# A change to a kernel

A Trainium2 kernel in raw Bass. Each change is traced through the code before it is run; then its result is given, and at the end why.

## The inputs

From the reference program:

~~~python
D_MODEL = 1024
BATCH = 1
SEQ = 256
DEPTH = 2
N_A = DEPTH // 2
N_B = DEPTH - N_A
HEAD_DIM = 64
MIX_WIDTH = D_MODEL
MEM_HEADS = 4
MEM_WIDTH = MEM_HEADS * HEAD_DIM
MEM_LEN = 256
CONV_CH = MIX_WIDTH - MEM_WIDTH
CONV_K = 3
NSA_HEADS = CONV_CH // HEAD_DIM
NSA_KV_GROUPS = 2
NSA_HPG = NSA_HEADS // NSA_KV_GROUPS
N_BRANCH = 3
NSA_Q_WIDTH = NSA_HEADS * HEAD_DIM
NSA_GATE_WIDTH = NSA_HEADS * N_BRANCH
CMP_LEN = 32
CMP_STRIDE = 16
CMP_HIDDEN = 256
SEL_BLOCK = 64
SEL_TOPK = 16
N_LOCAL_SEL = 2
WINDOW = 512
Q_BLOCK = 128
REL_BUCKETS = 32
REL_MAX_DIST = 1024
FF_DIM = 4 * D_MODEL
EPS = 1e-6
NEG = -1e30
FORCE_SCORE = 1e4
DEPTH_2 = 1
CHUNK = 64
NORM_EPS = 1e-6
RWKV_HEAD = 64
RWKV_WIDTH = D_MODEL
RWKV_HEADS = RWKV_WIDTH // RWKV_HEAD
DECAY_LORA = 64
AAA_LORA = 64
GATE_LORA = 128
RWKV_GN_EPS = 64e-5
RWKV_SPLITS = (RWKV_WIDTH, 2 * RWKV_WIDTH, 3 * RWKV_WIDTH, 3 * RWKV_WIDTH + DECAY_LORA, 3 * RWKV_WIDTH + DECAY_LORA + AAA_LORA)
SSD_WIDTH = 2 * D_MODEL
def setup_inputs(seed=0):
    out = dict(first_inputs(seed))
    for name, value in second_inputs(seed + 1).items():
        if name != "x":
            out[name + "_2"] = value
    return out
def setup_inputs(seed=0):
    import zlib
    import numpy as np
    out = dict(_drawn_inputs(seed))
    spreads = {}
    factors = {'b_q_gain': 5.214,
     'k_gain': 3.906,
     'mem_norm': 4.303,
     'mem_q_gain': 8.0,
     'mem_k_gain': 4.683,
     'b_gate_2': 3.558,
     'rwkv_w_decay_2': 4.713,
     'rwkv_k_k_2': 8.729,
     'rwkv_ln_g_2': 5.847,
     'rwkv_ln_b_2': 8.0,
     'ssd_norm_g_2': 3.428,
     'b_router_group_2': 38.469,
     'b_router_expert_2': 42.945,
     'cmp_pos': 2.811,
     'rwkv_r_k_2': 4.353,
     'ffn_norm_g_2': 4.361}
    for name, (base, spread) in spreads.items():
        noise = np.random.default_rng([zlib.crc32(name.encode()), seed]).standard_normal(out[name].shape)
        drawn = base * np.exp(spread * noise) if base else spread * noise
        out[name] = jnp.asarray(drawn.astype(out[name].dtype))
    for name, factor in factors.items():
        out[name] = (out[name] * factor).astype(out[name].dtype)
    return out
~~~

## The kernel

This version passes the check below. Parts that the changes do not touch are left out, as marked.

~~~python
from contextlib import ExitStack, contextmanager
import numpy as np
import concourse.bass as bass
from concourse import mybir
F32 = mybir.dt.float32
F32R = mybir.dt.float32r
BF16 = mybir.dt.bfloat16
I32 = mybir.dt.int32
ALU = mybir.AluOpType
ACT = mybir.ActivationFunctionType
AX = mybir.AxisListType
P = 128
S = 256
NT = S // P
D = 1024
KD = D // P
# ... lines 17 to 35 left out
CT = 64
CH = S // CT
R_COLS = 3 * RW + 2 * LORA + P
SW = 2048
SH = SW // HD
SG = 4
# ... lines 42 to 55 left out
def constants():
# ... lines 57 to 59 left out
    parts["minus_half"] = np.full((P, 32), -0.5)
# ... lines 61 to 95 left out
def three(pe, dst, left, right, start, stop):
    inside = not (start or stop)
    pe.matmul(dst, left[0], right[0], start=start, stop=False, skip_group_check=inside)
    pe.matmul(dst, left[0], right[1], start=False, stop=False, skip_group_check=inside)
    return pe.matmul(dst, left[1], right[0], start=False, stop=stop, skip_group_check=inside)
class Turning:
    def __init__(self, x, bank, ident, part, gain, turned, led, left):
        self.x, self.bank, self.ident, self.part, self.gain = x, bank, ident, part, gain
# ... lines 104 to 134 left out
        _, kc, cols = self.src[n]
# ... lines 136 to 141 left out
        before = [u for u in range(n - RING, -1, -RING) if self.src[u] is not None][:1]
        assert not before or before[0] < end
        if before and before[0] in self.done:
# ... lines 145 to 152 left out
def program(nc, a, out, at, dumps=()):
    with ExitStack() as ctx:
# ... lines 155 to 161 left out
        def sem(name):
            used.append(nc.alloc_semaphore(name=f"{name}_{len(seen)}_{len(used)}"))
# ... lines 164 to 177 left out
        ps = ctx.enter_context(nc.psum_tensor("ps", [P, 8, 512], F32))
# ... lines 179 to 246 left out
        def keep_warm(pe, n, bank=7):
# ... lines 248 to 250 left out
        def stage(name, n_jobs, produce, consume, on_vector=lambda j: j % 2 == 0, uses=(), loads=(), ahead=0):
            full, free_v, free_a = sem(name + "_full"), sem(name + "_free_v"), sem(name + "_free_a")
# ... lines 253 to 257 left out
            with meeting() as block:
                @block.tensor
                def _(pe):
                    for j in range(n_jobs):
# ... lines 262 to 264 left out
                        produce(pe, j, bank(j)).then_inc(full, 1)
                    for u, j in dict(uses).items():
                        stream.done[u] = (full, j + 1)
                @block.vector
                def _(dve):
                    chain = Chain(dve, chain_v)
                    for j in range(n_jobs):
                        if on_vector(j):
                            dve.wait_ge(full, j + 1)
                            consume(dve, j, bank(j), chain, True).then_inc(free_v, 1)
                @block.scalar
                def _(act):
                    chain = Chain(act, chain_a)
                    for j in range(n_jobs):
                        if not on_vector(j):
                            act.wait_ge(full, j + 1)
# ... lines 281 to 289 left out
        def split_stage(name, units, consume, src, pair=None, depth=3, on_vector=lambda j: j % 2 == 0, loads=(),
                        act_then=None, dve_then=None, on_pool=None, early=None, ahead=0, warm_after=0, turning=None):
            full, used, free_v, free_a = (sem(f"{name}_{s}") for s in ("full", "used", "free_v", "free_a"))
            w_hi, w_lo, h_hi, h_lo = (sem(f"{name}_{s}") for s in ("w_hi", "w_lo", "h_hi", "h_lo"))
# ... lines 294 to 301 left out
            whole = [], []
            n_full = n_used = 0
            for _, _, products in units:
                n_used += 1
                whole[1].append((used, n_used))
                done = [p[0] for p in products if p[6]]
                whole[0].append(done)
                n_full += len(done)
                n_used += not done
                whole[1].append((full, n_full) if done else (used, n_used))
            with ExitStack() as on:
# ... lines 313 to 317 left out
                def piece(n):
                    u = units[n // 2][0]
                    raw = stream.view(u)[:, (n % 2) * half_chunks:(n % 2 + 1) * half_chunks, :]
                    cols = stream.src[u][2]
                    return raw, [p[:, n % depth, 0:half_chunks * cols].rearrange("p (k c) -> p k c", c=cols)
                                 for p in w_split]
# ... lines 324 to 327 left out
                def programme(split_w, split_h, empty, later=None, split_next=None, turn=None):
                    for n in range(min(depth, n_pieces)):
                        for s in steps(n):
                            if own and n < len(groups):
                                split_h(n, s)
                            split_w(n, s)
# ... lines 334 to 336 left out
                    for n in range(len(units)):
                        for p in (2 * n + depth, 2 * n + 1 + depth):
                            if p < n_pieces:
                                split_w(p, slice(0, half_chunks))
# ... lines 341 to 344 left out
                        for j in whole[0][n]:
                            empty(j)
                        if later:
                            for j in whole[0][n - 1] if n else ():
                                later(j)
                    if later:
                        for j in whole[0][-1]:
                            later(j)
                with meeting() as block:
# ... lines 354 to 358 left out
                    def _(pe):
                        keep_warm(pe, 8)
                        for n, (u, first_chunk, products) in enumerate(units):
                            for half in range(2):
                                _, w = piece(2 * n + half)
                                for step, (job, kind, c0, width, t, first, last) in \
                                        [(s, p) for s in steps(2 * n + half) for p in products]:
                                    if job == products[0][0]:
                                        pe.wait_ge(w_lo, after(2 * n + half, step))
                                        if own:
                                            g = groups.index(first_chunk + half * half_chunks)
                                            pe.wait_ge(h_lo, after(g, step))
# ... lines 371 to 373 left out
                                    for k in range(step.start, step.stop):
# ... lines 375 to 378 left out
                                        if kind == "feature":
                                            mm = three(pe, bank(job)[:, 0:S], wk, [p[:, c, :] for p in pair],
                                                       start=begin, stop=end)
                                        else:
                                            mm = three(pe, bank(job)[:, 0:width],
                                                       [p[:, c, t * P:(t + 1) * P] for p in pair], wk,
                                                       start=begin, stop=end)
                                    if last and half == 1:
                                        mm.then_inc(full, 1)
# ... lines 388 to 396 left out
                    def _(act):
                        chain = Chain(act, chain_a)
                        def split_w(n, s):
                            u = units[n // 2][0]
                            act.wait_ge(stream.sems[u % RING], stream.need[u])
                            if n >= depth:
                                act.wait_ge(*whole[1][n - depth])
                            raw, w = piece(n)
                            act.activation(w[0][:, s, :], raw[:, s, :], ACT.Copy).then_inc(w_hi, 1)
# ... lines 406 to 408 left out
                        def empty(j):
                            if not on_vector(j):
                                act.wait_ge(full, j + 1)
# ... lines 412 to 420 left out
                        programme(split_w, split_h, empty, split_next=split_next,
                                  turn=turning and (lambda: turning.scalar(act)))
                    @block.vector
                    def _(dve):
                        chain = Chain(dve, chain_v)
                        def split_w(n, s):
                            dve.wait_ge(w_hi, after(n, s))
                            raw, w = piece(n)
                            dve.tensor_tensor(w[1][:, s, :], raw[:, s, :], w[0][:, s, :].bitcast(F32), ALU.subtract)\
                                .then_inc(w_lo, 1)
                        def split_h(g, s):
                            dve.wait_ge(h_hi, after(g, s))
                            c = slice(groups[g] + s.start, groups[g] + s.stop)
                            dve.tensor_tensor(pair[1][:, c, :], src[:, c, :], pair[0][:, c, :].bitcast(F32),
                                              ALU.subtract).then_inc(h_lo, 1)
                        def empty(j):
                            if on_vector(j):
                                dve.wait_ge(full, j + 1)
# ... lines 439 to 447 left out
                        programme(split_w, split_h, empty, later if dve_then else None, split_next,
                                  turning and (lambda: turning.vector(dve)))
                    @block.sync
                    def _(sp):
                        for dst, source in loads:
                            sp.dma_start(dst, source).then_inc(loaded, 16)
                        for n, (u, _, _) in enumerate(units):
                            stream.done[u] = (w_lo, 2 * (n + 1) + 2)
# ... lines 456 to 510 left out
        for name, _, n in gain_rows:
# ... lines 512 to 526 left out
        rows_landed = ctx.enter_context(nc.semaphore("rows_landed"))
        def opening(mem, rows, table, hb, kn, kv, sq, st):
            squared, diag, stat = sb("open_squared", [P, NT, D], on=opened), \
                sb("open_diag", [P, 2, NT, P], on=opened), sb("open_stat", [P, 2, 2, NT], on=opened)
# ... lines 531 to 537 left out
            full, kv_v, kv_a, k_squares, k_sums, k_added, k_roots, k_scaled, k_made, k_turned = \
                (sem("open_" + s) for s in ("full", "kv_v", "kv_a", "k_squares", "k_sums", "k_added", "k_roots",
# ... lines 540 to 545 left out
            with meeting() as block:
# ... lines 547 to 568 left out
                def _(sp):
# ... lines 570 to 572 left out
                    for l in range(2):
                        stream.done[u0 + l] = (full, NT * (l + 1))
# ... lines 575 to 591 left out
                def _(act):
# ... lines 593 to 607 left out
                    for l in range(2):
                        act.wait_ge(full, NT * l + 2)
# ... lines 610 to 620 left out
                def _(dve):
# ... lines 622 to 644 left out
                    def take_kv(l):
                        dve.wait_ge(full, NT * l + 1)
# ... lines 647 to 683 left out
                def _(pe):
                    def turn_rows(i, bank, c0):
                        pe.transpose(ps[:, bank, c0:c0 + P], rows[:, i, :], ident).then_inc(rows_turned, 1)
                    def project_memory(j):
# ... lines 688 to 690 left out
                        token_tile(pe, u0 + l, 0, 2 * MW, t, ps[:, j]).then_inc(full, 1)
# ... lines 692 to 1094 left out
        def mlp(layer, h_near, h_far, w_first):
# ... lines 1096 to 1104 left out
            ups, rest, rect, squared, hid_hi, hid_lo, downs, closed, w_hi, w_lo = \
                (sem(f"mlp{layer}_{s}") for s in ("ups", "rest", "summed", "squared", "hid_hi", "hid_lo", "downs",
                                                  "closed", "w_hi", "w_lo"))
            nm = UC // P
            nb = nm // 2
            with ExitStack() as on:
# ... lines 1111 to 1131 left out
                with meeting() as block:
                    @block.tensor
                    def _(pe):
                        def unit_products(i, b, first=False):
                            w = [[piece_slot(p, b * pieces + half) for p in w_split] for half in range(2)]
                            pe.wait_ge(w_lo, i * (body * pieces) + (b * pieces + 2))
                            for m0 in range(0, nm, 2):
                                for m, k in [(m0 + m, 4 * half + k) for half in range(2) for m in range(2)
                                             for k in range(4)]:
                                    if first and k == 4 and m == 0:
                                        pe.wait_ge(turning.left, KD // 2)
                                    hi, lo = (p[:, k % 4, m * P:(m + 1) * P] for p in w[k // 4])
                                    if k:
                                        pe.matmul(ps[:, m, 0:S], lo, h_part(k)[:, 0:S], start=False, stop=False,
                                                  skip_group_check=True)
                                    mm = pe.matmul(ps[:, m], hi, h_part(k), start=(k == 0),
                                                   stop=(k == KD - 1), skip_group_check=True)
                                    if not k:
                                        pe.matmul(ps[:, m, 0:S], lo, h_part(k)[:, 0:S], start=False, stop=False,
                                                  skip_group_check=True)
                                mm.then_inc(ups, 1)
                            for half in range(2):
                                j = b * pieces + 2 + half
                                w = [piece_slot(p, j) for p in w_split]
                                pe.wait_ge(w_lo, i * (body * pieces) + (j + 1))
                                pe.wait_ge(hid_lo, i * (body * nb) + (b * nb + half + 1))
                                for k in range(2):
                                    f = 2 * half + k
                                    for t in range(NT):
                                        for h in range(2):
                                            mm = three(pe, acc(t, h), [p[:, f, t * P:(t + 1) * P] for p in hid],
                                                       [p[:, k, h * UC:(h + 1) * UC] for p in w],
                                                       start=first and f == 0, stop=False)
                                mm.then_inc(downs, 1)
                        turning.tensor(pe)
                        for b in range(body):
                            unit_products(0, b, first=b == 0)
                        with pe.Fori(1, trips) as i:
                            for b in range(body):
                                unit_products(i, b)
                        close_sums(pe, closed)
                    @block.scalar
                    def _(act):
# ... lines 1175 to 1183 left out
                        def turn(i, b, last=False):
                            for m in range(nb):
                                done = i * (body * nb) + (b * nb + m + 1)
# ... lines 1187 to 1210 left out
                    def _(dve):
                        def split(i, j):
                            jj = j % (body * pieces)
                            dve.wait_ge(w_hi, i * (body * pieces) + (j + 1))
                            dve.tensor_tensor(piece_slot(w_split[1], jj), raw_piece(jj),
                                              piece_slot(w_split[0], jj).bitcast(F32), ALU.subtract).then_inc(w_lo, 1)
                        def turn(i, b, last=False):
                            for m in range(nb):
                                done = i * (body * nb) + (b * nb + m + 1)
# ... lines 1220 to 1231 left out
                        dve.tensor_copy(begun[:, 1:2], c_("noughts")[0:1, 0:1]).then_inc(w_lo, 2)
# ... lines 1233 to 1251 left out
                    def _(sp):
                        stream.prefetch(sp, u0)
                        with sp.Fori(0, trips - 1) as i:
                            for n in range(RING):
                                sp.wait_ge(w_lo, i * (body * pieces) + 2 * (n + 1))
                                sp.dma_start(stream.view(u0 + n), (up_v, down_v)[n % 2][i + 1, n // 2])\
                                    .then_inc(stream.sems[n], 16)
                        for n in range(RING):
                            stream.done[u0 + n_units - RING + n] = (w_lo, (trips - 1) * body * pieces + 2 * (n + 1))
# ... lines 1261 to 1724 left out
        def rwkv_prepare(on, lora, r, k, v, w_da, w_g, qr, bh, kh, kk, carry, bonus, gate):
# ... lines 1726 to 1732 left out
            (kk_made, opened, squared, up, up_out, lengths, rooted, inverted, spread, khat, centred, exps, chain_v,
             chain_p) = (sem("rw_" + n) for n in ("kk_made", "opened", "squared", "up", "up_out", "lengths", "rooted",
# ... lines 1735 to 1748 left out
            with meeting() as block:
                @block.tensor
                def _(pe):
                    keep_warm(pe, 9)
                    pe.wait_ge(opened, 1)
# ... lines 1754 to 1800 left out
                def _(act):
                    act.activation(lora[0:LORA, 0, :], lora[0:LORA, 0, :], ACT.Tanh).then_inc(opened, 1)
# ... lines 1803 to 1835 left out
                def _(dve):
# ... lines 1837 to 1847 left out
                    whole = sums[:, :, CT - 1].rearrange("p (c n) -> p c n", n=CH)
                    chain(dve.tensor_tensor(carry[:, :, :], mids, whole, ALU.subtract))
# ... lines 1850 to 1887 left out
        def rwkv_chunks(on, v, r, k, gate, bonus, qr, bh, kh, kk, carry):
# ... lines 1889 to 1944 left out
            def products(pe, g, p, s):
                bank = lambda b: ps[:, 4 * p + b].rearrange("p (u n) -> p u n", n=CT)
                last = s == n_steps - 1
                for u in range(per):
                    i = g * per + u
                    for hp in range(2):
# ... lines 1951 to 1953 left out
                        elif s % 2:
# ... lines 1955 to 2020 left out
            def sequence(pe, n, s, p):
                for c in range(own * p, own * (p + 1)):
# ... lines 2023 to 2025 left out
                    for hp in range(2):
# ... lines 2027 to 2031 left out
                        elif s == 1:
# ... lines 2033 to 2054 left out
            with meeting() as block:
# ... lines 2056 to 2072 left out
                def _(dve):
                    chain = Chain(dve, work)
                    wide = lambda z: z.unsqueeze(2).broadcast_to([P, RC, HD])
                    def step(n, s, p):
# ... lines 2077 to 2080 left out
                        elif s == 1:
# ... lines 2082 to 2085 left out
                            by_head = lambda z: z.rearrange("p (c f) -> p c f", c=own)
                            last = dve.tensor_tensor(by_head(states[:, (n + 1) % 2, p, :]), by_head(src),
                                                     carry[:, own * p:own * (p + 1), n:n + 1]
                                                     .broadcast_to([P, own, HD]), ALU.mult)
                        last.then_inc(seq_taken, 1)
                    def centre(n):
                        dve.wait_ge(y_out, 2 * n + 2)
                        chain(dve.tensor_reduce(st[:, 0], y[:, n], AX.X, ALU.add))
                        chain(dve.tensor_scalar(st[:, 0], st[:, 0], 1.0 / HD, None, ALU.mult))
                        dve.tensor_tensor(y[:, n], y[:, n], wide(st[:, 0]), ALU.subtract).then_inc(centred, 1)
                    def spread(n):
                        dve.wait_ge(squared, n + 1)
                        chain(dve.tensor_reduce(st[:, 1], sq, AX.X, ALU.add))
                        dve.tensor_scalar(st[:, 1], st[:, 1], 1.0 / HD, GN_EPS, ALU.mult, ALU.add).then_inc(spun, 1)
                    def finish(n):
                        dve.wait_ge(rooted, n + 1)
                        chain(dve.reciprocal(st[:, 0], st[:, 2]))
                        chain(dve.tensor_tensor(y[:, n], y[:, n], wide(st[:, 0]), ALU.mult))
                        chain(dve.tensor_tensor(y[:, n], y[:, n], gate[:, n], ALU.mult))
                        chain(dve.tensor_tensor(y[:, n], y[:, n], extra[:, n], ALU.add))
                    for n in range(CH):
                        for s in range(3):
                            for p in range(2):
                                if (n, s, p) in at_step:
                                    step(n, s, p)
                            if n:
                                (centre, spread, finish)[s](n - 1)
                    for part in (centre, spread, finish):
                        part(CH - 1)
                @block.scalar
                def _(act):
                    def outcome(n):
                        for p in range(2):
                            act.wait_ge(y_made, 2 * n + p + 1)
                            act.activation(y[:, n, own * p:own * (p + 1), :],
                                           ps[:, 4 * p + 3, 0:UC // 2].rearrange("p (c f) -> p c f", c=own), ACT.Copy)\
                                .then_inc(y_out, 1)
                    def spread(n):
                        act.wait_ge(centred, n + 1)
                        if n:
                            act.wait_ge(spun, n)
                        act.activation(sq, y[:, n], ACT.Square).then_inc(squared, 1)
                        act.wait_ge(spun, n + 1)
                        act.activation(st[:, 2], st[:, 1], ACT.Sqrt).then_inc(rooted, 1)
                    for n in range(CH):
                        outcome(n)
                        spread(n)
        def ssd(keep):
            HG = SH // SG
            GW = SW // SG
            with ExitStack() as on:
                bc = sb("ssd_bc", [P, 2 * SG, S], on=on)
                xs = sb("ssd_x", [P, NT, SW], on=on)
                dt_tok = sb("ssd_dt_tok", [P, 2, NT, SH], on=on)
                u0, ud = unit["xbc"], unit["dt"]
                with ExitStack() as on2:
                    dts = sb("ssd_dt", [SH, 6, S], on=on2)
                    xT = sb("ssd_xT", [P, SW // P, S], on=on2)
                    nx, nb = SW // P, 2 * SG
# ... lines 2145 to 2151 stand in the diff
                        (sem("dt_" + s) for s in ("full", "in", "work", "acted", "made", "turned", "taken", "row_out"))
                    w_hi, w_lo, h_hi, h_lo = (sem("xbc_" + s) for s in ("w_hi", "w_lo", "h_hi", "h_lo"))
                    h_pair = [sb("xbc_h_" + s, [P, KD, S], F32R, on=on2) for s in ("hi", "lo")]
                    w_pair = [sb("xbc_w_" + s, [P, 2, KD * S], F32R, on=on2) for s in ("hi", "lo")]
                    def piece(n):
                        raw = stream.view(u0 + n // 2)[:, :, (n % 2) * S:(n % 2 + 1) * S]
                        return raw, [w[:, n % 2, :].rearrange("p (k c) -> p k c", c=S) for w in w_pair]
                    whole = slice(0, KD)
                    begun = [slice(0, KD // 2), slice(KD // 2, KD)]
                    z_, e_, u_, d_, l_, out_ = (dts[:, i, :] for i in range(6))
# ... lines 2162 to 2181 stand in the diff
                                for t in range(NT):
                                    if i4:
                                        pe.wait_ge(xs_out, 2 * i4 + t - 1)
                                    for i in range(4):
                                        mm = pe.transpose(ps[:, 6 + t, i * P:(i + 1) * P],
                                                          xT[:, i4 * 4 + i, t * P:(t + 1) * P], ident)
# ... lines 2188 to 2197 stand in the diff
                                for t in range(NT):
                                    lo = (i * NT + t) * SH
                                    mm = pe.transpose(ps[:, 6, lo:lo + SH], src[:, t * P:(t + 1) * P], ident[0:SH, 0:SH])
                            mm.then_inc(dt_turned, 1)
                            pe.wait_ge(xs_out, nx // 2)
                            keep_warm(pe, 24)
                        @block.scalar
                        def _(act):
                            def split_w(n, s):
                                if n < 2:
# ... lines 2208 to 2214 stand in the diff
                                act.activation(h_pair[0][:, s, :], hT[:, s, :], ACT.Copy).then_inc(h_hi, 1)
# ... lines 2216 to 2231 stand in the diff
                                    act.activation(xs[:, t, i4 * 512:(i4 + 1) * 512], ps[:, 6 + t], ACT.Copy)\
                                        .then_inc(xs_out, 1)
                            act.wait_ge(dt_in, 1)
                            act.activation(e_, z_, ACT.Abs).then_inc(acted, 1)
                            act.wait_ge(acted, 1)
                            act.activation(e_, e_, ACT.Exp, scale=-1.0).then_inc(acted, 1)
# ... lines 2238 to 2258 stand in the diff
                            dve.tensor_scalar(z_, ps[0:SH, 7, 0:S], ssd_cols[:, 0:1], None, ALU.add).then_inc(dt_in, 1)
                            def split_w(n, s):
                                dve.wait_ge(w_hi, n + 2 if s.stop == KD else 1)
                                raw, w = piece(n)
                                dve.tensor_tensor(w[1][:, s, :], raw[:, s, :], w[0][:, s, :].bitcast(F32), ALU.subtract)\
                                    .then_inc(w_lo, 1)
                            for i, s in enumerate(begun):
                                dve.wait_ge(h_hi, i + 1)
                                dve.tensor_tensor(h_pair[1][:, s, :], hT[:, s, :], h_pair[0][:, s, :].bitcast(F32),
                                                  ALU.subtract).then_inc(h_lo, 1)
                                split_w(0, s)
                            split_w(1, whole)
                            taps = Chain(dve, tap_chain)
                            def other_taps(j):
                                dve.wait_ge(raw_out, j + 1)
                                d = part(j)
                                for tap in (2, 1, 0):
                                    back = 3 - tap
                                    last = dve.scalar_tensor_tensor(d[:, back:], raws[:, j % n_raw, 0:S - back],
                                                                    col("ssd_conv_w", tap * (nx + nb) + j), d[:, back:],
                                                                    ALU.mult, ALU.add)
                                    if tap:
                                        taps(last)
                                last.then_inc(tapped, 1)
                            def widths():
                                chain = Chain(dve, work)
                                dve.wait_ge(acted, 3)
                                chain(dve.tensor_scalar(u_, e_, 1.0, None, ALU.add))
                                chain(dve.tensor_scalar(d_, u_, -1.0, None, ALU.add))
                                chain(dve.tensor_scalar(out_, d_, 0.0, None, ALU.is_equal))
                                chain(dve.tensor_tensor(out_, out_, e_, ALU.mult))
                                chain(dve.tensor_scalar(d_, d_, 1e-30, None, ALU.max))
                                dve.wait_ge(acted, 4)
                                chain(dve.reciprocal(u_, d_))
                                chain(dve.tensor_tensor(e_, e_, u_, ALU.mult))
                                chain(dve.tensor_tensor(e_, e_, l_, ALU.mult))
                                chain(dve.tensor_tensor(e_, e_, out_, ALU.add))
                                chain(dve.tensor_scalar(z_, z_, 0.0, None, ALU.max))
                                chain(dve.tensor_tensor(z_, z_, e_, ALU.add))
                                chain(dve.tensor_scalar(d_, z_, ssd_cols[:, 2:3], -1.0, ALU.mult, ALU.mult))
# ... lines 2299 to 2313 stand in the diff
                        @block.sync
                        def _(sp):
                            stream.done[ud] = (dt_full, 1)
                            for n in range(6):
                                stream.done[u0 + n] = (w_lo, 2 * (n + 1) + 1)
                            stream.prefetch(sp, u0 + 3)
                            sp.wait_ge(dt_made, 1)
                            sp.dma_start(acs_row, u_).then_inc(row_out, 16)
                            stream.prefetch(sp, u0 + 6)
                            sp.wait_ge(row_out, 16)
                uz = unit["z"]
                assert GW == UC and HG * 2 == NT * KD
                HH = HG // 2
                n_gc = GW // P
                y_pair = [sb("ybT_" + s, [P, SW // P, S], F32R, on=keep, side="right") for s in ("hi", "lo")]
                u_out = sb("ssd_u", [P, 2, NT, GW], on=on)
                acs = sb("ssd_acs", [P, 2, HH, S], on=on)
                cb = sb("ssd_cb", [P, SG, 3 * P], on=on)
                xdt = sb("ssd_xdt", [P, 2, NT, GW], on=on)
                seg = sb("ssd_seg", [P, 2, 3 * P], on=on)
                dec = sb("ssd_dec", [P, 2, 3 * P], on=on)
                mix = sb("ssd_mix", [P, 2, 3 * P], on=on)
                xd = sb("ssd_xd", [P, 2, GW], on=on)
                junk = sb("ssd_junk", [P, NT, GW], on=on)
                st = sb("ssd_st", [P, 2, SG, NT], on=on)
                cb_made, cb_taken, rows_in, segs, decs, mixes, xdts, given, finished, chain_sem = \
                    (sem("ssd_" + s) for s in ("cb_made", "cb_taken", "rows_in", "segs", "decs", "mixes", "xdts",
                                               "given", "finished", "chain"))
                rows_in2, z_made, z_opened = sem("ssd_rows_in2"), sem("z_made"), sem("z_opened")
                sums, means, roots, normed, y_turned, y_hi, y_lo = \
                    (sem("sn_" + s) for s in ("sums", "means", "roots", "normed", "turned", "hi", "lo"))
                z_bank = lambda g, t: ps[:, 2 * (g % 2) + t]
                y_bank = lambda g, half: z_bank(g, 1 if g + 2 < SG else 1 - half)
                incl = c_("strict_incl")[:, P:]
                per_head = lambda z: z.rearrange("p (h d) -> p h d", d=HD)
                wide = lambda z: z.unsqueeze(2).broadcast_to([P, HG, HD])
                with meeting() as block:
                    @block.sync
                    def _(sp):
                        for q in range(2 * SG):
                            if q >= 2:
                                sp.wait_ge(segs, (q - 1) * HH)
                            sp.dma_start(acs[:, q % 2, :, :], bass.AP(acs_row.tensor, q * HH * S, [[0, P], [1, HH * S]])
                                         .rearrange("p (h s) -> p h s", h=HH)).then_inc((rows_in, rows_in2)[q % 2], 16)
                        for g in range(SG):
                            stream.done[uz + g] = (z_made, NT * (g + 1))
                        stream.prefetch(sp, uz + SG)
                    @block.tensor
                    def _(pe):
                        def turn_y(g, half):
                            pe.wait_ge(normed, NT * (g + 1))
                            pe.wait_ge(z_opened, NT * (g + 1))
                            if half:
                                pe.wait_ge(y_lo, 2 * g + 1)
                            for c in range(2):
                                for t in range(NT):
                                    mm = pe.transpose(y_bank(g, half)[:, c * S + t * P:c * S + (t + 1) * P],
                                                      u_out[:, g % 2, t, (2 * half + c) * P:(2 * half + c + 1) * P],
                                                      ident)
                            mm.then_inc(y_turned, 1)
# ... lines 2374 to 2408 left out
                    def _(act):
                        def open_z(g, t):
# ... lines 2411 to 2413 left out
                            act.activation(u_out[:, g % 2, t, :], z_bank(g, t), ACT.Silu).then_inc(z_opened, 1)
# ... lines 2415 to 2743 left out
        def experts_stage(h_tok, rank_col, more, landed_more, gate_parts, eye, rows_stored, final_row, final_landed,
# ... lines 2745 to 2753 left out
            with ExitStack() as on:
# ... lines 2755 to 2773 left out
                names = ("selected", "gathered", "h_in", "grown", "grown_out", "turned", "opened", "hid_ready",
                         "lowered", "y_out", "y_rest", "spread_made", "spread_ready", "closed")
                (selected, gathered, h_in, grown, grown_out, turned, opened, hid_ready, lowered, y_out, y_rest,
# ... lines 2777 to 2790 left out
                with meeting() as block:
# ... lines 2792 to 2853 left out
                    def _(act):
                        load_flag("act", act)
                        def expert(i, b):
# ... lines 2857 to 2859 left out
                            act.activation(opened_sb[:, :, :], turned_gate, ACT.Silu).then_inc(opened, 1)
# ... lines 2861 to 2871 left out
                    def _(dve):
# ... lines 2873 to 2893 left out
                        def expert(i, b, last=False):
                            if not last:
                                select(i, b + 1)
                            dve.wait_ge(opened, i * body + (b + 1))
# ... lines 2898 to 2977 left out
        def late_experts(flags, row, landed_row, stored):
# ... lines 2979 to 2983 left out
            grown, opened, hid_ready, downs, weighed, rows_landed = \
                (sem("late_" + s) for s in ("grown", "opened", "hidden", "downs", "weighed", "rows_landed"))
            landed = [sem(f"late_landed_{s}") for s in range(RING)]
            nm = DE // P
            nb = nm // 2
# ... lines 2989 to 2991 left out
            with ExitStack() as on:
# ... lines 2993 to 3001 left out
                with nc.Block() as block:
                    @block.tensor
                    def _(pe):
                        with pe.If(flags["pe"] > 0):
# ... lines 3006 to 3009 left out
                            with pe.Fori(0, trips) as i:
                                for b in range(body):
# ... lines 3012 to 3025 left out
                                    for f in range(nm):
                                        if f % 2 == 0:
                                            pe.wait_ge(hid_ready, i * (body * nb) + (b * nb + f // 2 + 1))
# ... lines 3029 to 3036 left out
                    def _(act):
                        with act.If(flags["act"] > 0):
                            with act.Fori(0, trips) as i:
                                for b in range(body):
                                    for m in range(nb):
                                        act.wait_ge(grown, i * (body * 2 * nb) + (b * 2 * nb + m + 1))
                                        act.activation(both(act_, m), ps[:, m], ACT.Silu).then_inc(opened, 1)
# ... lines 3044 to 3050 left out
                    def _(dve):
                        with dve.If(flags["dve"] > 0):
                            dve.wait_ge(rows_landed, 16)
                            with dve.Fori(0, trips) as i:
                                rows_i = gates[:, bass.ds(i * body, body), :]
                                for b in range(body):
                                    for m in range(nb):
                                        dve.wait_ge(opened, i * (body * nb) + (b * nb + m + 1))
# ... lines 3059 to 3061 left out
                                        dve.wait_ge(weighed, i * (body * nb) + (b * nb + m + 1))
                                        dve.wait_ge(grown, i * (body * 2 * nb) + (b * 2 * nb + nb + m + 1))
# ... lines 3064 to 3080 left out
                    def _(sp):
                        def load(n, i):
# ... lines 3083 to 3085 left out
                            else:
# ... lines 3087 to 3090 left out
                                else:
                                    sp.wait_ge(grown, j * (body * 2 * nb) + (b * 2 * nb + (kind + 1) * nb))
# ... lines 3093 to 3116 left out
        with ExitStack() as on:
            kn = sb("mem_kn", [P, 2, NT, MW], on=on)
            with ExitStack() as opened:
                opening(sb("mem", [P, NT, D], on=opened), sb("rows", [P, 3, P], on=opened),
                        sb("table", [NBK + 1, NH], on=opened), sb("dist_rows", [NH, 512], on=opened), kn,
                        sb("mem_kv", [P, 2, NT, 2 * MW], on=opened), sb("mem_sq", [P, 2, NT, MW], on=opened),
                        sb("mem_st", [P, 2, 2, NT, MH], on=opened))
# ... lines 3124 to 3202 left out
~~~

## The check

Each version is built for the chip and then run in the instruction-level simulator with its race detector on. The run must end, and the outputs must be finite and agree with the reference within bounds. A version can fail by a data race, a semaphore race, a deadlock, NaN or inf, wrong values, a read of memory that it has not written, or a refusal by the build. The simulator fills memory that was never written with NaN and refuses most reads of bytes that still belong to an earlier tile. The race detector takes semaphore waits and drains, with what follows from them, as order. Queue order serves between TensorE's matmuls and transposes, except in the row-tile case below; on another engine it does not order a compute instruction's write after an earlier compute instruction's read, whatever the distance. It also counts as data races, when nothing orders them, two engines on one PSUM bank and 32-partition quadrant, reads included; two matmuls from different row tiles of one tiling mode into one bank and quadrant; and two Pool instructions in which different Q7 cores both read or both write the same 16 partitions, the cores being counted from each operand's start partition. A wait on an engine's compute instruction covers its earlier compute instructions. Most reads of SBUF or PSUM bytes last written under another tensor's name are refused, padding included.

## Change 1, to the kernel above

~~~diff
--- before.py
+++ after.py
@@ -2145,7 +2145,7 @@
                     n_raw = 3
                     raws = sb("ssd_raw", [P, n_raw, S], on=on2)
                     part = lambda j: xT[:, j, :] if j < nx else bc[:, j - nx, :]
-                    chunk_bank = lambda j: ps[:, (j // 2) % 6, (j % 2) * S:(j % 2 + 1) * S]
+                    chunk_bank = lambda j: ps[:, j % 6, 0:S]
                     full, raw_out, tapped, tap_chain, opened, x_turned, xs_out = \
                         (sem("xbc_" + s) for s in ("full", "raw_out", "tapped", "tap_chain", "opened", "x_turned", "xs_out"))
                     dt_full, dt_in, work, acted, dt_made, dt_turned, dt_taken, row_out = \
@@ -2162,20 +2162,19 @@
                     with meeting() as block:
                         @block.tensor
                         def _(pe):
-                            def unit_products(unit_n):
-                                for n in (2 * unit_n, 2 * unit_n + 1):
-                                    if n >= 6:
-                                        pe.wait_ge(raw_out, 2 * (n - 5))
-                                    _, w = piece(n)
-                                    for i in range(2):
-                                        for k in range(KD):
-                                            if n == 0 and i == 0 and k in (0, KD // 2):
-                                                pe.wait_ge(h_lo, 1 + k // (KD // 2))
-                                                pe.wait_ge(w_lo, 1 + k // (KD // 2))
-                                            elif n and i == 0 and k == 0:
-                                                pe.wait_ge(w_lo, n + 2)
-                                            mm = three(pe, chunk_bank(2 * n + i), [p[:, k, i * P:(i + 1) * P] for p in w],
-                                                       [p[:, k, :] for p in h_pair], start=(k == 0), stop=(k == KD - 1))
+                            def piece_products(n):
+                                if n >= 3:
+                                    pe.wait_ge(raw_out, 2 * (n - 2))
+                                _, w = piece(n)
+                                for i in range(2):
+                                    for k in range(KD):
+                                        if n == 0 and i == 0 and k in (0, KD // 2):
+                                            pe.wait_ge(h_lo, 1 + k // (KD // 2))
+                                            pe.wait_ge(w_lo, 1 + k // (KD // 2))
+                                        elif n and i == 0 and k == 0:
+                                            pe.wait_ge(w_lo, n + 2)
+                                        mm = three(pe, chunk_bank(2 * n + i), [p[:, k, i * P:(i + 1) * P] for p in w],
+                                                   [p[:, k, :] for p in h_pair], start=(k == 0), stop=(k == KD - 1))
                                     mm.then_inc(full, 1)
                             def turn_x(i4):
                                 pe.wait_ge(opened, 4 * i4 + 4)
@@ -2188,10 +2187,10 @@
                                     mm.then_inc(x_turned, 1)
                             stream.arrived(pe, ud)
                             feature_chunk(pe, ud, 0, SH, ps[0:SH, 7, 0:S]).then_inc(dt_full, 1)
-                            for n in range(6):
-                                unit_products(n)
-                                if 1 <= n <= nx // 4:
-                                    turn_x(n - 1)
+                            for n in range((nx + nb) // 2):
+                                piece_products(n)
+                                if n >= 4 and n % 2 == 0:
+                                    turn_x(n // 2 - 2)
                             pe.wait_ge(dt_made, 1)
                             pe.wait_ge(xs_out, nx // 2 - 1)
                             for i, src in enumerate((z_, u_)):
@@ -2208,7 +2207,7 @@
                                     act.wait_ge(stream.sems[u0 % RING], stream.need[u0])
                                 else:
                                     act.wait_ge(stream.sems[(u0 + n // 2) % RING], stream.need[u0 + n // 2])
-                                    act.wait_ge(full, n - 1)
+                                    act.wait_ge(full, 2 * (n - 1))
                                 raw, w = piece(n)
                                 act.activation(w[0][:, s, :], raw[:, s, :], ACT.Copy).then_inc(w_hi, 1)
                             for s in begun:
@@ -2216,16 +2215,15 @@
                                 split_w(0, s)
                             split_w(1, whole)
                             def first_tap(j):
-                                act.wait_ge(full, j // 2 + 1)
+                                act.wait_ge(full, j + 1)
                                 if j >= n_raw:
                                     act.wait_ge(tapped, j - n_raw + 1)
                                 act.activation(part(j), chunk_bank(j), ACT.Identity, bias=col("ssd_conv_b", j),
                                                scale=col("ssd_conv_w", 3 * (nx + nb) + j))
                                 act.activation(raws[:, j % n_raw, :], chunk_bank(j), ACT.Copy).then_inc(raw_out, 1)
-                            def open_unit(n):
-                                for j in range(4 * n, 4 * n + 4):
-                                    act.wait_ge(tapped, j + 1)
-                                    act.activation(part(j), part(j), ACT.Silu).then_inc(opened, 1)
+                            def open_chunk(j):
+                                act.wait_ge(tapped, j + 1)
+                                act.activation(part(j), part(j), ACT.Silu).then_inc(opened, 1)
                             def take_x(i4):
                                 for t in range(NT):
                                     act.wait_ge(x_turned, 2 * i4 + t + 1)
@@ -2238,21 +2236,17 @@
                             act.activation(ssd_cols[:, 2:3], ssd_cols[:, 1:2], ACT.Exp).then_inc(acted, 1)
                             act.wait_ge(work, 1)
                             act.activation(l_, u_, ACT.Ln).then_inc(acted, 1)
-                            for n in range(6):
-                                if n:
-                                    for j in range(4 * n - 4, 4 * n):
-                                        first_tap(j)
-                                if n + 1 < 6:
-                                    split_w(2 * n + 2, whole)
-                                if n:
-                                    open_unit(n - 1)
-                                if 2 <= n <= nx // 4 + 1:
-                                    take_x(n - 2)
-                                if n + 1 < 6:
-                                    split_w(2 * n + 3, whole)
-                            for j in range(20, 24):
-                                first_tap(j)
-                            open_unit(5)
+                            for n in range((nx + nb) // 2):
+                                if 2 * (n + 2) < nx + nb:
+                                    split_w(n + 2, whole)
+                                for j in (2 * n, 2 * n + 1):
+                                    first_tap(j)
+                                    if n:
+                                        open_chunk(j - 2)
+                                if n >= 4 and n % 2 == 0:
+                                    take_x(n // 2 - 2)
+                            for j in range(nx + nb - 2, nx + nb):
+                                open_chunk(j)
                         @block.vector
                         def _(dve):
                             dve.wait_ge(dt_full, 1)
@@ -2299,15 +2293,11 @@
                                 chain(dve.memset(l_, 1.0))
                                 dve.tensor_tensor_scan(u_, l_, d_, 0.0, ALU.mult, ALU.add).then_inc(dt_made, 1)
                             widths()
-                            for n in range(6):
-                                if n:
-                                    for j in range(4 * n - 4, 4 * n):
-                                        other_taps(j)
-                                if n + 1 < 6:
-                                    split_w(2 * n + 2, whole)
-                                    split_w(2 * n + 3, whole)
-                            for j in range(20, 24):
-                                other_taps(j)
+                            for n in range((nx + nb) // 2):
+                                if 2 * (n + 2) < nx + nb:
+                                    split_w(n + 2, whole)
+                                for j in (2 * n, 2 * n + 1):
+                                    other_taps(j)
                             dve.wait_ge(dt_turned, 1)
                             dve.tensor_copy(dt_tok[:, :, :, :], ps[:, 6, 0:2 * NT * SH]
                                             .rearrange("p (i t h) -> p i t h", i=2, t=NT))
~~~

### Trace

**Step 1. Hunks in order.**
- `chunk_bank`: from half banks `(j // 2) % 6` to one chunk per bank, `ps[:, j % 6, 0:S]`; banks 0 to 5.
- `piece_products(n)`: replaces the two-piece `unit_products`; touches `raw_out`, `h_lo`, `w_lo`, `full`. `mm.then_inc(full, 1)` is unchanged text but now sits inside `for i`.
- PE loop: 12 trips, `turn_x(n // 2 - 2)` at even n from 4.
- ACT `split_w`: waits `full` at `2 * (n - 1)`.
- `first_tap` waits `full` at `j + 1`; `open_unit` becomes `open_chunk(j)`.
- ACT loop: 12 trips of split, tap, open and `take_x`, with a tail of two opens.
- DVE loop: 12 trips of one split and two `other_taps`.

**Step 2. Counts.** `nx = 2048 // 128 = 16` and `nb = 8`, so there are 24 chunks, 12 pieces and 6 units. The increment line has 36 spaces of indentation, and `for i in range(2):` now has 32. It therefore fires once per chunk, after k = 7, and `full` ends at 24. Chunk j gives value j+1. `first_tap(j)` waits `j + 1`, which is exactly its own chunk. The old wait `j // 2 + 1` belonged to a per-piece count, and both of its users have been converted. `stream.done` in this block uses `w_lo` and `dt_full`, not `full`.

**Step 3. Can PE overwrite an unread PSUM bank?** Pieces 0, 1, 2 fill banks 0 to 5 with no wait, one bank per chunk. Piece 3 writes chunks 6 and 7 in banks 0 and 1 and waits `raw_out >= 2`. The increment is on the second ACT read of each chunk, and a wait on it covers the earlier Identity read too. Piece 7 writes chunks 14, 15 in banks 2, 3; it waits 10, so chunks 8 and 9, the former owners, have been read. Piece 11 writes chunks 22, 23 in banks 4, 5; it waits 18, covering 16 and 17. The four chunks still unread occupy the other four banks, so ACT never reads a bank that PE is writing. A half-bank width of 256 fp32 fits, and `start=(k == 0)` clears only bits of a bank that holds no live group. Closed by `pe.wait_ge(raw_out, 2 * (n - 2))`.

**Step 4. Weight slots.** `w_pair` has two slots, n % 2. ACT writes slot 0 for piece 2 after `full >= 2`: chunks 0 and 1, all of piece 0. Piece 3 waits 4; piece 11 waits 20, the end of piece 9. That also orders the DVE read of the old hi half, because PE waited for `w_lo` before those products. DVE writes the lo half after `w_hi >= n + 2`, which follows the same `full`. Values of `w_hi` and `w_lo`: piece 0 gives 1 and 2, piece 1 gives 3, piece n gives n+2. PE waits 1 and 2 at n = 0, then n + 2. All agree.

**Step 5. Are all pieces split?** The guard `2 * (n + 2) < 24` holds for n up to 9, so pieces 2 to 11 are split on both ACT and DVE, each once and in order. `stream.done[u0 + n] = (w_lo, 2 * (n + 1) + 1)`: unit 0 at 3, unit 5 at 13, the second piece of each unit. This remains right. The prefetch internals are left out, but their done thresholds and the order of splits are the same as before. SP's `dt_made` wait is met by `widths()`, which still runs before the DVE loop and needs only ACT work placed before ACT's loop.

**Step 6. Does the new order deadlock at the start?** ACT trip 0: split 2 needs `full` 2, from piece 0, already split before the loops. Tap 0 needs 1, tap 1 needs 2. DVE trip 0: split 2 needs `w_hi` 4, then `other_taps(0)` and `(1)` need `raw_out` 1 and 2. ACT trip 1: split 3 needs `full` 4 from piece 1. Tap 2, open 0 (`tapped` 1), tap 3 (`tapped` 1), open 1 (`tapped` 2). DVE trip 1 split 3 needs `w_hi` 5, issued before those taps on ACT. DVE has finished taps 0 and 1 before it, so neither engine holds the other.

**Step 7. Middle trip, n = 4.** PE piece 4 needs `w_lo` 6 from trip 2 and `raw_out` 4 from trip 1. Then `turn_x(0)` needs `opened` 4: chunk 3 opens beside tap 5 in ACT trip 2. ACT trip 4 splits piece 6 after `full` 10, which piece 4 posts before the transposes; taps 8 and 9 need 9 and 10. `take_x(0)` then needs `x_turned` 1 and 2, posted by the same PE trip. Nothing in that PE trip waits on something behind ACT's `take_x(0)`.

**Step 8. Later turns.** PE n = 6, `turn_x(1)`: `opened` 8 comes from open 7 beside tap 9 in ACT trip 4; `xs_out` 1 then 2 come from `take_x(0)`, also trip 4. ACT trip 4 needs only PE pieces up to 4 and `turn_x(0)`. At n = 10, `turn_x(3)` needs `opened` 16 from trip 8 and `xs_out` 5 and 6 from `take_x(2)` in trip 8. Four turns and four takes occur, giving `xs_out` 8; the later waits 7 and 8 can be met.

**Step 9. The tail.** PE piece 11 waits `raw_out` 18 (trip 8) and `w_lo` 13 (trip 9). ACT trip 11 taps 22 and 23 and opens 20 and 21; the tail opens 22 and 23. `opened` grows in chunk order without gaps. DVE finishes taps 22 and 23 before waiting `dt_turned`, while PE reaches that point with `dt_made` and `xs_out` 7 available.

**Step 10. The raw ring of three.** Tap 3 overwrites raws slot 0 and waits `tapped >= 1`, after `other_taps(0)`. Tap 23 waits 21, after chunk 20 was used. Is `other_taps(j)` a race with ACT's Silu on the same `part(j)`? `open_chunk` waits `tapped >= j + 1`, and tapping itself waits `raw_out >= j + 1`, which covers Identity's write. PE reads `xT` only after `opened`.

**Step 11. Banks 6 and 7.** Chunks never reach them. DVE's read of `ps[0:SH, 7, 0:S]` precedes its first `tapped`, hence `opened` 4 and the first `turn_x`. The dt transposes enter bank 6 after `xs_out` 7, the last read of it, and the warming of bank 7 follows 8. Operands keep their types, engines and memory; no buffer grows.

**Step 12. Weighing.** Every rescaled threshold matches the per-chunk count, and the interleaving advances on all trips. The riskiest new access is PE reusing bank j % 6 for piece n, closed by `pe.wait_ge(raw_out, 2 * (n - 2))`. Residual doubt lies with the unseen prefetch code, whose inputs are unchanged. The forecast is a pass.

Verdict before the run: it passes the check (chance of passing: 94 in 100).

### Result

The version passed the check. It also gave the right result on a Trainium2 chip.

## Why change 1 passed

A near version failed with a data race:

~~~text
PsumBankConflict: PSUM bank conflict (core 0): Activation READ(ps) and the earlier PE WRITE(ps) both use PSUM bank 4, partitions 0-31, and nothing orders them: the earlier instruction is PE instruction #6453 and engine Activation is only synchronized with PE instructions through #6433.
Prior Instruction I-9406 :  PE Matmult out=[dt.float32@ps_set+2304:[[4096, 128], [1, 256]]] in=[dt.float32r@xbc_h_lo_set+1536:[[2048, 128], [1, 256]], dt.float32r@xbc_w_hi_set+1664:[[4096, 128], [1, 128]]] start_tensor_calc=False stop_tensor_calc=False tile_size=(128, 128) tile_position=(0, 0) 
[cut]
~~~

From that version to this one:

~~~diff
--- before.py
+++ after.py
@@ -2146,5 +2146,5 @@
                     raws = sb("ssd_raw", [P, n_raw, S], on=on2)
                     part = lambda j: xT[:, j, :] if j < nx else bc[:, j - nx, :]
-                    chunk_bank = lambda j: ps[:, (j // 2) % 6, (j % 2) * S:(j % 2 + 1) * S]
+                    chunk_bank = lambda j: ps[:, j % 6, 0:S]
                     full, raw_out, tapped, tap_chain, opened, x_turned, xs_out = \
                         (sem("xbc_" + s) for s in ("full", "raw_out", "tapped", "tap_chain", "opened", "x_turned", "xs_out"))
@@ -2164,6 +2164,6 @@
                         def _(pe):
                             def piece_products(n):
-                                if n >= 6:
-                                    pe.wait_ge(raw_out, 2 * (n - 5))
+                                if n >= 3:
+                                    pe.wait_ge(raw_out, 2 * (n - 2))
                                 _, w = piece(n)
                                 for i in range(2):
~~~

The weakest place is the overlap of ACT taps with PE products now that `mm.then_inc(full, 1)` fires per chunk. After `act.wait_ge(full, j + 1)` ACT reads chunk j while PE may be in chunk j+1. `chunk_bank = lambda j: ps[:, j % 6, 0:S]` puts neighbours in different banks. Reuse six chunks later is held by `pe.wait_ge(raw_out, 2 * (n - 2))`: piece n overwrites the banks of chunks 2n-6 and 2n-5.

The near version kept `(j // 2) % 6` with halves of 256 columns. Its message shows a PE write at `ps_set+2304` = 4·512 + 256, the odd half of bank 4. The offset `xbc_w_hi_set+1664` = 6·256 + 128 gives slot 0, k = 6, i = 1. By address that is chunk 9 or 21, and since ACT's `split_w(6)` waits `full` 10 before tap 8, it is chunk 21; the ACT read is of chunk 20, the even half. #6453 is the 20th matmul of its chunk, so #6433 is the last of the preceding one, the instruction that increments `full`.

The rule is in the message and in the PSUM skill page: two engines collide per bank and quadrant, even at disjoint columns. The kernel before change 1 also shared banks, but `full` rose once per piece and `act.wait_ge(full, j // 2 + 1)` held ACT until both halves were written.

The trace in hindsight. Step 3 decided it, with step 2: one chunk per bank, a `full` count per chunk, and bank reuse behind `raw_out`. The recount agrees: piece 3 waits 2, piece 7 waits 10, piece 11 waits 18, each covering exactly the chunks six earlier. Step 3 says that ACT never reads a bank PE is writing, and the printed waits bear this out. It did not spell out that the old half banks would collide under the new count. Step 5 rested in part on left-out prefetch code; the pass settles that doubt for the simulator, and the right result reported from the chip agrees.

To carry over. When a completion count is made finer, from two PSUM regions to one, check that the region just released shares no bank and quadrant with the one TensorE writes next, and recompute the reuse wait from the new bank mapping.
